# A change to a kernel

A Trainium2 kernel in Tile. Each change is traced through the code before it is run; then its result is given, and at the end why.

## The inputs

From the reference program:

~~~python
D_MODEL = 1024
BATCH = 1
SEQ = 1024
DEPTH = 1
HEAD_DIM = 64
HEADS_PER_GROUP = 4
DILATED_GROUPS = ((128, 1), (512, 4), (2048, 16))
N_ATTN_GROUPS = len(DILATED_GROUPS)
N_ATTN_HEADS = N_ATTN_GROUPS * HEADS_PER_GROUP
ATTN_WIDTH = N_ATTN_HEADS * HEAD_DIM
ATTN_OUT_WIDTH = HEADS_PER_GROUP * HEAD_DIM
BLOCK = 128
N_BUCKETS = 32
MAX_DISTANCE = 2048
NEG_INF = -1e30
SSM_GROUP = 16
SSM_WIDTH = 512
SSM_GROUPS = SSM_WIDTH // SSM_GROUP
SSM_STATE = 64
DT_MIN = 1e-3
DT_MAX = 1e-1
D_FF = 2816
EPS = 1e-6
IN_WIDTH = 3 * ATTN_WIDTH + SSM_WIDTH + 2 * D_MODEL
kernel_name = "hybrid_dilated_attn_s5_macaron"
~~~

The reference program's inputs, by name, type and shape:

~~~text
x: float32 [1, 1024, 1024]
ffn1_norm: float32 [1, 1024]
ffn1_w_gate: float32 [1, 1024, 2816]
ffn1_w_up: float32 [1, 1024, 2816]
ffn1_w_down: float32 [1, 2816, 1024]
mix_norm: float32 [1, 1024]
w_in: float32 [1, 1024, 4864]
gate_bias: float32 [1, 2048]
rel_bias_table: float32 [32, 12]
ssm_a_re: float32 [1, 32, 64]
ssm_a_im: float32 [1, 32, 64]
ssm_log_dt: float32 [1, 32]
ssm_b_re: float32 [1, 32, 64, 16]
ssm_b_im: float32 [1, 32, 64, 16]
ssm_c_re: float32 [1, 32, 16, 64]
ssm_c_im: float32 [1, 32, 16, 64]
ssm_d: float32 [1, 512]
ssm_w_glu: float32 [1, 512, 1024]
w_attn_branch: float32 [1, 256, 1024]
w_ssm_branch: float32 [1, 512, 1024]
w_out: float32 [1, 1024, 1024]
ffn2_norm: float32 [1, 1024]
ffn2_w_gate: float32 [1, 1024, 2816]
ffn2_w_up: float32 [1, 1024, 2816]
ffn2_w_down: float32 [1, 2816, 1024]
final_norm: float32 [1024]
~~~

## The kernel

This version passes the check below. Parts that the changes do not touch are left out, as marked.

~~~python
import math
from contextlib import ExitStack
import numpy as np
import concourse.bass as bass
import concourse.tile as tile
from concourse import mybir
from concourse._compat import with_exitstack
F32 = mybir.dt.float32
F32R = mybir.dt.float32r
I32 = mybir.dt.int32
AF = mybir.ActivationFunctionType
OP = mybir.AluOpType
AX = mybir.AxisListType
S = 1024
D = 1024
KD = 8
NT = 8
FF = 2816
NF = FF // 128
EPS = 1e-6
# ... lines 21 to 39 left out
def tile_layer(ctx: ExitStack, tc: tile.TileContext, w, out: bass.AP, taps=None):
    nc = tc.nc
    ctx.enter_context(tc.manual_schedule())
    consts = ctx.enter_context(tc.tile_pool(name="consts", bufs=1))
# ... lines 44 to 46 left out
    V, A, G, P = nc.vector, nc.scalar, nc.gpsimd, nc.tensor
    def bank(i):
        return ps.tile([128, 512], F32, name=f"bank{i}", tag=f"bank{i}")
    def slot(name, dt=F32):
        return sb.tile([128, 1024], dt, name=name, tag="g", bufs=41)
    def half_slot(name):
        return sb.tile([128, 512], F32, name=name, tag="h", bufs=15)
    def two(name):
        t = slot(name)
        return t[:, :512], t[:, 512:]
    def dt_(shape, name):
        return dram.tile(list(shape), F32, name=name)
    def split(hi, lo, src, scale=None, e=None):
        if scale is None:
            A.copy(out=hi, in_=src)
            (e or V).tensor_tensor(out=lo, in0=src, in1=hi.bitcast(F32), op=OP.subtract)
        else:
            A.activation(out=hi, in_=src, func=AF.Copy, scale=scale)
            V.scalar_tensor_tensor(lo, src, scale, hi.bitcast(F32), op0=OP.mult, op1=OP.subtract)
    pid = half_slot("pid")[:, :128]
    G.iota(pid, pattern=[[1, 128]], base=0, channel_multiplier=-1, allow_small_or_imprecise_dtypes=True)
    ident = consts.tile([128, 128], F32, name="ident")
    V.tensor_scalar(ident, pid, 0.0, None, op0=OP.is_equal)
    gains = consts.tile([128, 3, KD], F32, name="gains")
# ... lines 71 to 74 left out
    def load_to(n):
        while st["load"] < min(n, len(loads)):
            raws[st["load"]] = loads[st["load"]]()
            st["load"] += 1
    def pump(to):
        to = min(to, len(makes))
        while st["make"] < to:
            while st["pre"] < min(st["make"] + st["pre_ahead"], len(makes)):
                need, pre = makes[st["pre"]][:2]
                load_to(need)
                if pre:
                    pre()
                st["pre"] += 1
            units[st["make"]] = makes[st["make"]][2]()
            st["make"] += 1
            nx = makes[min(st["make"], len(makes) - 1)]
            load_to(nx[0] + min(st["rb"], nx[3]))
    def next_unit(ahead=None):
        n = st["use"]
        st["use"] += 1
        pump(n + 1 + (st["ahead"] if ahead is None else ahead))
        return units.pop(n)
    def pair(name):
        t = slot(name, F32R)
        return t[:, :512], t[:, 512:]
    def plain(dma):
        i = len(loads)
        def load():
            r = slot("wraw")
            dma(r)
            return r
        def make():
            hi, lo = slot("whi", F32R), slot("wlo", F32R)
            split(hi, lo, raws.pop(i), None, G)
            return hi, lo
        loads.append(load)
        makes.append((i + 1, None, make, 9))
    def small(src):
# ... lines 113 to 117 left out
        def make():
            p = pair("ap")
            split(p[0], p[1], raws.pop(i))
# ... lines 121 to 123 left out
    def cols(ap, c0, n=128):
        k = ap.shape[0] // 128
        src = ap.rearrange("(k p) c -> p k c", p=128)[:, :, c0:c0 + n]
        plain(lambda r: nc.sync.dma_start(out=r.rearrange("p (k c) -> p k c", k=k), in_=src))
    def mm3(pt, lhs, rhs, start, stop, more=False):
        P.matmul(pt, lhsT=lhs[0], rhs=rhs[0], start=start, stop=False, skip_group_check=more)
        P.matmul(pt, lhsT=lhs[0], rhs=rhs[1], start=False, stop=False, skip_group_check=more)
        P.matmul(pt, lhsT=lhs[1], rhs=rhs[0], start=False, stop=stop, skip_group_check=more)
    HALF = (slice(0, 512), slice(512, 1024))
    def proj(pt, u, rhs, off=0, step=128, k0=0, k1=None):
        n = len(rhs)
        for k in range(k0, n if k1 is None else k1):
            kk = slice(off + step * k, off + step * k + 128)
            mm3(pt, (u[0][:, kk], u[1][:, kk]), rhs[k], k == 0, k == n - 1)
# ... lines 138 to 144 stand in the diff
        if dve:
            V.tensor_tensor_reduce(o, x, x, 1.0, 0.0, OP.mult, OP.add, acc)
# ... lines 147 to 156 stand in the diff
            E.tensor_scalar(m, r, r, z, op0=OP.mult, op1=OP.mult)
            E.tensor_scalar(r, m, 1.5, r, op0=OP.add, op1=OP.mult)
    pend = []
    def settle(left=0):
        while len(pend) > left:
            pend.pop(0)()
    def norm_to(t):
        h, i = divmod(t, 4)
        V.tensor_scalar(XN[t], X[t], SS[h][:, 1, i:i + 1], None, op0=OP.mult)
    def rstd_first(h, i0, i1, E):
        y, r, m, _, z = (SS[h][:, i, i0:i1] for i in range(5))
        E.tensor_scalar(y, y, 1.0 / D, EPS, op0=OP.mult, op1=OP.add)
        E.tensor_scalar(z, y, -0.5, None, op0=OP.mult)
        E.tensor_scalar(r.bitcast(I32), y.bitcast(I32), -0.5, float(0x5F3759DF), op0=OP.mult, op1=OP.add)
        for _ in range(3):
            E.tensor_tensor(out=m, in0=r, in1=r, op=OP.mult)
            E.tensor_tensor(out=m, in0=m, in1=z, op=OP.mult)
            if E is V:
                E.scalar_tensor_tensor(r, m, 1.5, r, op0=OP.add, op1=OP.mult)
            else:
                E.tensor_scalar(m, m, 1.5, None, op0=OP.add)
                E.tensor_tensor(out=r, in0=m, in1=r, op=OP.mult)
    def norm_act(t):
        h, i = divmod(t, 4)
        A.activation(out=XN[t], in_=X[t], func=AF.Copy, scale=SS[h][:, 1, i:i + 1])
    def turned(h, k, b):
        pt = bank(b)
        for i in range(4):
# ... lines 185 to 256 stand in the diff
    def seven(ap, c0):
        c = {}
        def load(d2):
            def f():
                r = slot("wraw").rearrange("p (k c) -> p k c", k=4)
                src = ap[512 * d2:512 * d2 + 512, c0:c0 + 256].rearrange("(k p) c -> p k c", p=128)
                nc.sync.dma_start(out=r, in_=src)
                c[f"a1{d2 + 1}"], c[f"a2{d2 + 1}"] = r[:, :, :128], r[:, :, 128:]
                return None
            return f
        def comb(name, a, b, op, into=None):
            def f():
                o = c[into] if into else half_slot(name).rearrange("p (k c) -> p k c", k=4)
                V.tensor_tensor(out=o, in0=c[a], in1=c[b], op=op)
                c[name] = o
            return f
        pre = {"S2": (comb("S1", "a21", "a22", OP.add), comb("S2", "S1", "a11", OP.subtract)),
               "S3": (comb("S3", "a21", "a11", OP.subtract, "a21"),),
               "S4": (comb("S4", "a12", "S2", OP.subtract, "S2"),)}
        def make(name):
            def f():
                p = pair("wp")
                pv = [x.rearrange("p (k c) -> p k c", k=4) for x in p]
                split(pv[0], pv[1], c[name])
                if name == "S1":
                    del c["S1"]
                return p
# ... lines 284 to 286 left out
    def seven_units(ms):
# ... lines 288 to 290 left out
        for x, n in enumerate(FIRST):
            makes.extend((i + (j + 1 if x == 0 else len(us) + j + 1),) + m[2][n] + (min(x, 1) * 0,)
                         for j, m in enumerate(us))
        i = len(loads)
        for j, m in enumerate(us):
# ... lines 296 to 300 left out
    aD = dt_((NF // 2, 7, 128, 512), "aD")
    def ffn_units(i):
        g, u, d = (w[f"ffn{i}_w_{n}"][0] for n in ("gate", "up", "down"))
        ms = [seven(x, 256 * c) for c in range(NF // 2) for x in (g, u)]
        seven_units(ms)
        down_units(d, NF // 2, lambda n, c: small(aD[c, n]))
    MID = "in the middle of a product"
    def product(pt, a, b, new):
        for k in range(4):
            kk = slice(128 * k, 128 * k + 128)
            mm3(pt, (a[0][:, kk], a[1][:, kk]), b[k], new and k == 0, k == 3, not new)
            if k == 1:
                yield MID
# ... lines 314 to 316 left out
        def add(self, o, t, then=None):
# ... lines 318 to 327 left out
            while self:
                self.step()
    def sevens(H, second_half, n, banks, head_banks, spare, emit, each, scale=lambda m: None, freed=None):
        head = {}
        def keep(m, pt):
            s1 = half_slot("s1")
            if scale(m) is None:
                A.copy(out=s1, in_=pt)
            else:
                A.activation(out=s1, in_=pt, func=AF.Copy, scale=scale(m))
            return s1
        def plus(m, o, pt, t):
            if scale(m) is None:
# ... lines 341 to 355 stand in the diff
                next(second_half)
# ... lines 357 to 363 stand in the diff
        def used(m, name):
            if freed is not None and m == n - 1:
                del H[name]
                freed.append(name)
        def matrix(m):
            b0, b1, b2 = banks(m)
            if m in head:
                pa, s1 = head.pop(m)
                emit(m, (0, 0), pa, None)
            else:
                pa = bank(b0)
                yield from product(pa, next_unit(), H["b11"], True)
                used(m, "b11")
                s1 = keep(m, pa)
                yield
                px = bank(b1)
                yield from product(px, next_unit(), H["T2"], True)
                used(m, "T2")
                plus(m, s1, px, s1)
                yield
                yield from product(pa, next_unit(), H["b21"], False)
                used(m, "b21")
                emit(m, (0, 0), pa, None)
                yield
            py = bank(b2)
            yield from product(py, next_unit(), H["T1"], True)
            used(m, "T1")
# ... lines 391 to 393 left out
            pz = bank(b1)
            yield from product(pz, next_unit(), H["T3"], True)
            used(m, "T3")
            emit(m, (1, 1), pz, s2)
            yield
            yield from product(py, next_unit(), H["b22"], False)
            used(m, "b22")
            emit(m, (0, 1), py, s1)
            yield
            yield from product(pz, next_unit(), H["T4"], False)
            used(m, "T4")
            emit(m, (1, 0), pz, s1)
            yield
# ... lines 407 to 414 stand in the diff
        SG, late, AB, slow = {}, Stores(), {}, []
        def emit(m, blk, pt, sbf):
            c, up = divmod(m, 2)
            if not up:
                t = half_slot("sg")
                if sbf is None:
                    A.activation(out=t, in_=pt, func=AF.Silu)
                else:
                    V.tensor_tensor(out=t, in0=pt, in1=sbf, op=OP.add)
                    A.activation(out=t, in_=t, func=AF.Silu)
                SG[blk] = t
            else:
                t = SG.pop(blk)
# ... lines 428 to 434 left out
                if blk == (1, 0):
                    combine_left(c, dict(AB))
                    AB.clear()
        def combine_left(c, ab):
            def tt(o, a, b, op):
                def f():
                    if o == "S1":
                        ab["S1"], ab["S2"] = two("S12")
                    elif o not in ab:
                        ab[o] = half_slot(o)
                    G.tensor_tensor(out=ab[o], in0=ab[a], in1=ab[b], op=op)
                    store(o)
                return f
            def store(*names):
                late.extend((aD[c, LEFT.index(n)], ab[n]) for n in names)
            store((0, 0), (1, 0), (1, 1))
            slow.extend((tt("S1", (0, 1), (1, 1), OP.add), tt("S2", "S1", (0, 0), OP.subtract),
                         tt((0, 1), (0, 0), (0, 1), OP.subtract), tt("S4", (1, 0), "S2", OP.subtract)))
        def each():
# ... lines 454 to 460 stand in the diff
    LEFT = ((0, 0), (1, 0), "S2", "S1", "S4", (0, 1), (1, 1))
    def down_units(d, n, left):
        ev, od, t1 = {}, {}, {}
        def load(x, c, r):
            def f():
                x[c] = slot("wraw")
                nc.sync.dma_start(out=x[c], in_=d[128 * r:128 * r + 128, :])
            return f
        def tt(o, a, b, op):
            return lambda: G.tensor_tensor(out=o(), in0=a(), in1=b(), op=op)
        def t1_(c):
            def f():
                t1[c] = half_slot("T1")
                G.tensor_tensor(out=t1[c], in0=od[c][:, HALF[1]], in1=ev[c][:, HALF[0]], op=OP.subtract)
            return f
        for m in range(7):
            for c in range(n):
                def e(i, c=c):
                    return lambda: ev[c][:, HALF[i]]
                def o(i, c=c):
                    return lambda: od[c][:, HALF[i]]
                if m < 2:
                    loads.append(load((ev, od)[m], c, 2 * c + m))
                pre = {1: tt(e(1), o(1), e(1), OP.subtract), 2: tt(e(0), e(1), e(0), OP.add), 3: t1_(c),
                       4: tt(e(0), o(0), e(0), OP.subtract)}.get(m)
                raw = (e(0), o(0), e(0), lambda c=c: t1.pop(c), lambda c=c: od.pop(c)[:, HALF[1]], e(1),
                       lambda c=c: ev.pop(c)[:, HALF[0]])[m]
                def make(raw=raw):
                    p = pair("wp")
                    split(p[0], p[1], raw())
# ... lines 491 to 493 left out
    def down(n, src, scale, before, after, flag=None, tail=4):
        U1, U2, U4 = [{} for _ in range(3)]
        pts, late = {}, min(4, n - 1)
        def load_x_(h):
            for t in range(4 * h, 4 * h + 4):
                X[t] = slot("x")
                nc.sync.dma_start(out=X[t], in_=src(t))
        def onto(t, hh, v):
            V.scalar_tensor_tensor(X[t][:, HALF[hh]], v, scale, X[t][:, HALF[hh]], op0=OP.mult, op1=OP.add)
        def prod(m, side, new, tail, fin, first=None):
            U = {}
            def acc(c, i):
                wu, a = U[c]
                if new and c == 0:
                    pts[side, i] = bank(4 * side + i)
                tt = slice(128 * i, 128 * i + 128)
                mm3(pts[side, i], (a[0][:, tt], a[1][:, tt]), wu, new and c == 0, c == n - 1, not new)
            for c in range(n - tail):
                U[c] = next_unit(), next_unit()
                for i in range(4):
                    acc(c, i)
                del U[c]
# ... lines 516 to 518 left out
            for i in range(4):
                if first:
                    first(n - tail + i)
                for c in range(n - tail, n):
                    if i == 0:
                        U[c] = next_unit(), next_unit()
                    acc(c, i)
                fin(i, pts[side, i])
                yield
        def keep1(i, pt):
            U1[i], U2[i] = two("U")
            A.copy(out=U1[i], in_=pt)
        def keep(U):
            def f(i, pt):
                if i not in U:
                    U[i], U[i + 1] = two("U")
                V.tensor_tensor(out=U[i], in0=pt, in1=U1[i], op=OP.add)
# ... lines 536 to 539 left out
        def mix0(c):
            if c < 4:
                onto(c, 0, pts.pop((0, c)))
# ... lines 543 to 560 left out
        yield from prod(0, 0, True, 1, keep1)
        yield from prod(1, 0, False, 1, lambda i, pt: None)
        yield from prod(2, 1, True, 1, keep(U2))
        yield from prod(3, 1, False, 1, keep(U4), x0)
        yield from prod(4, 1, False, 4, end0, mix0)
        if flag is not None:
            flag.append(True)
        yield from prod(5, 0, True, 1, lambda i, pt: onto(4 + i, 1, pt), x1)
        yield from prod(6, 0, False, tail, end1, x1_done)
    def when(flag, gen):
        while not flag:
            yield
        yield from gen
    Ed = dt_((12, 128, 384), "Ed")
    def later(n, gen):
        for _ in range(n):
            yield
        yield from gen
    E1 = dt_((12, 384), "E1")
    def bias_tables():
        for g, d in enumerate(DIL):
            tab = consts.tile([4, NB], F32, name=f"tab{g}")
            A.dma_start(out=tab, in_=w["rel_bias_table"][:, 4 * g:4 * g + 4].rearrange("b h -> h b"),
                        allow_slow_non_contiguous=True)
            e = half_slot("e")[:4, :384]
            G.memset(e, NEG)
# ... lines 587 to 594 left out
            A.dma_start(out=E1[4 * g:4 * g + 4], in_=e)
            del e
            yield
        for _ in range(3):
            yield
        for h in range(12):
            A.dma_start(out=Ed[h], in_=E1[h:h + 1, :].to_broadcast([128, 384]))
            yield
    def bias_tile(g, hp):
# ... lines 604 to 607 left out
        if DIL[g] == 16:
            G.memset(t[64:128, :, 128:192], NEG)
# ... lines 610 to 623 left out
    def s5_base():
        zz = half_slot("z")
        z = [zz[:, 16 * i:16 * i + 16] for i in range(18)]
        zi = [zz[:, 288 + 16 * i:304 + 16 * i].bitcast(I32) for i in range(3)]
        lre, lim, ldt = z[0], z[1], z[2]
        raw = half_slot("raw")[:16, :384].rearrange("p (i x) -> p i x", i=3)
        A.dma_start(out=raw[:, 0], in_=w["ssm_a_re"][0].rearrange("(p a) n -> p (a n)", a=2))
        A.dma_start(out=raw[:, 1], in_=w["ssm_a_im"][0].rearrange("(p a) n -> p (a n)", a=2))
        ld = sb.tile([16, 2], F32, name="ld", tag="ld")
        A.dma_start(out=ld, in_=w["ssm_log_dt"][0].rearrange("(p a) -> p a", a=2))
        A.dma_start(out=DC, in_=w["ssm_d"][0].rearrange("(u p) -> p u", p=128), allow_slow_non_contiguous=True)
        bq = [half_slot("bq")[:, :256].rearrange("p (a c) -> p a c", c=16) for _ in range(2)]
        for i, nm in enumerate(("ssm_b_re", "ssm_b_im")):
            A.dma_start(out=bq[i], in_=bass.AP(tensor=w[nm].tensor, offset=w[nm].offset,
                                               ap=[[16, 128], [2048, 16], [1, 16]]))
        for _ in range(5):
            yield
        for a in range(2):
            nc.vector.tensor_copy(out=raw[:, 2, a * 64:(a + 1) * 64], in_=ld[:, a:a + 1].to_broadcast([16, 64]))
        yield
        pt = bank(7)
        for i in range(3):
            P.transpose(pt[:, i * 16:i * 16 + 16], raw[:, i, :], ident[:16, :16])
# ... lines 647 to 650 left out
        V = _Recorder(nc.vector, ops)
        ct = half_slot("ct")
        def tt(o, a, b, op):
            V.tensor_tensor(out=o, in0=a, in1=b, op=op)
        def rne(o, x, scale):
            V.tensor_scalar(o, x, scale, None, op0=OP.mult)
# ... lines 657 to 666 left out
        def exp_(o, x, k, r, t):
# ... lines 668 to 678 left out
            tt(k, k, t, OP.subtract)
# ... lines 680 to 709 left out
        V.tensor_scalar(c, c, 1.0, None, op0=OP.add)
        V.tensor_copy(out=zi[1], in_=k)
        V.tensor_scalar(zi[2], zi[1], 1, None, op0=OP.bitwise_and)
        V.tensor_copy(out=b1, in_=zi[2])
        V.tensor_scalar(zi[2], zi[1], 2, None, op0=OP.bitwise_and)
        ss, sc = z[12], z[13]
        V.tensor_copy(out=ss, in_=zi[2])
        tt(sc, ss, b1, OP.add)
        V.tensor_scalar(ss, ss, -1.0, 1.0, op0=OP.mult, op1=OP.add)
        V.tensor_scalar(z[14], sc, 1.0, None, op0=OP.is_ge)
        V.tensor_scalar(sc, sc, 3.0, None, op0=OP.is_lt)
# ... lines 721 to 743 left out
        tt(ci, ci, z[10], OP.subtract)
        V.reciprocal(out=den, in_=den)
        tt(cr, cr, den, OP.mult)
        tt(ci, ci, den, OP.mult)
        def cmul(o, a, b, shape):
# ... lines 749 to 755 left out
            tt(o[0], o[0], tv, OP.subtract)
# ... lines 757 to 789 left out
        V.tensor_copy(out=AIS[:, 1], in_=AW[:, 1, :, 0])
        V.tensor_reduce(out=DEL, in_=ident.rearrange("p (g c) -> p c g", c=16), axis=AX.X, op=OP.add)
# ... lines 792 to 806 left out
        for _ in range(4):
# ... lines 808 to 820 left out
    def s5_tile(ut):
# ... lines 822 to 834 left out
        W, CA = two("W"), slot("CA")
# ... lines 836 to 839 left out
        for o, X_, lo, sg in ((W, BB, 0, 1), (CAv, CT, 1, -1)):
# ... lines 841 to 869 left out
        V.tensor_copy(out=ks[:, 144:256], in_=pk[:, 16:128])
# ... lines 871 to 904 left out
        E = m12[:, 256:384].rearrange("p (i q k) -> p i q k", i=2, q=4)
        V.tensor_copy(out=E[:, :, :, 0:15], in_=Vr[:, :, :, 0:15, T5 - 1])
# ... lines 907 to 915 left out
        t2 = half_slot("t2")[:, :480].rearrange("p (q k m) -> p q k m", q=4, k=15)
# ... lines 917 to 929 left out
        pts = (bank(6), bank(7))
# ... lines 931 to 948 left out
    def s5_all():
        for ut in range(4):
            for _ in s5_tile(ut):
                late5.step()
                yield
        while len(saved) < 22:
            yield
        fetch(0, "vqk")
        late5.flush()
        done["s5"] = 4
# ... lines 959 to 970 left out
    def attention():
        I, SS, PP, EX = {}, {}, {}, {}
        def nk(it, b):
            return 256 if (it % 3 == 0 and b > 0) or (it % 3 == 1 and b % 2) else 128
        def scores(it, b):
# ... lines 976 to 981 left out
            pts = [t[:, 256 * (b % 2):256 * (b % 2) + n] for t in I["pts"]]
# ... lines 983 to 1082 left out
    def combine(hp):
# ... lines 1084 to 1100 left out
        V.tensor_tensor(out=nat(M, 4), in0=nat(R[0][:, 0], 4), in1=vw(R[1][:, 0], 4), op=OP.max)
        V.tensor_tensor(out=nat(M, 16), in0=nat(M, 16), in1=vw(R[2][:, 0], 16), op=OP.max)
        for g, d in enumerate(DIL):
            V.tensor_tensor(out=nat(Eg[:, g], d), in0=vw(R[g][:, 0], d), in1=nat(M, d), op=OP.subtract)
        A.activation(out=Eg, in_=Eg, func=AF.Exp)
# ... lines 1106 to 1108 left out
        V.tensor_tensor(out=nat(M, 4), in0=nat(R[0][:, 1], 4), in1=vw(R[1][:, 1], 4), op=OP.add)
        V.tensor_tensor(out=nat(M, 16), in0=nat(M, 16), in1=vw(R[2][:, 1], 16), op=OP.add)
        V.reciprocal(out=M, in_=M)
# ... lines 1112 to 1123 left out
        for g, d in enumerate(DIL):
            u, al = slot("uo"), slot("al")
# ... lines 1126 to 1134 left out
            G.tensor_tensor(out=o if g == 0 else al, in0=u, in1=al, op=OP.mult)
            yield
            if g:
                G.tensor_tensor(out=nat(o, d), in0=nat(o, d), in1=vw(al, d), op=OP.add)
            yield
        oT[hp] = (slot("ohi", F32R), slot("olo", F32R))
        split(oT[hp][0], oT[hp][1], o, 0.5)
        yield
    def att_all():
        while done["s5"] < 4:
            yield
        for _ in range(6):
            yield
        yield from attention()
    def att_sum(hp):
# ... lines 1150 to 1152 left out
        yield from combine(hp)
# ... lines 1154 to 1161 left out
    def project(H, second_half, freed):
        tiles, late = {}, Stores()
        def emit(m, blk, pt, t):
            n, i = MATS[m]
            j, h = blk
            if n == "g":
                gt, c = half_slot("gt"), 2 * i + j
                if t is None:
                    A.activation(out=gt, in_=pt, func=AF.Identity, bias=gbias[:, c:c + 1])
                else:
                    V.scalar_tensor_tensor(gt, pt, gbias[:, c:c + 1], t, op0=OP.add, op1=OP.add)
                late.add(Gd[c][:, HALF[h]], gt)
                return
            if h == 0 and j == 0:
                tiles[m, 0], tiles[m, 1] = slot("pr"), slot("pr")
            dst = tiles[m, j]
            if n == "u":
                dst = dst.rearrange("p (j m) -> p m j", j=T5)[:, 64 * h:64 * h + 64, ::-1]
                def nat(x):
                    return x.rearrange("p (m j) -> p m j", j=T5)
            else:
                d = DIL[i]
                r = 512 // d
                dst = (dst if d == 1 else t_order(dst, d))[:, r * h:r * h + r]
                def nat(x):
                    return x if d == 1 else x.rearrange("p (i r) -> p i r", r=d)
            if t is None:
                A.activation(out=dst, in_=nat(pt), func=AF.Copy, scale=0.125 if n == "q" else 1.0)
            elif n == "q":
                V.scalar_tensor_tensor(dst, nat(pt), 0.125, nat(t), op0=OP.mult, op1=OP.add)
            else:
                V.tensor_tensor(out=dst, in0=nat(pt), in1=nat(t), op=OP.add)
            if blk in ((0, 1), (1, 0)):
                if n == "u":
                    o, key = Ud[2 * i + j], ("u", 2 * i + j)
                else:
                    o, key = Pd[n][i + 3 * j], (n, i + 3 * j)
                late.add(o, tiles.pop((m, j)), lambda: saved.add(key))
        yield from sevens(H, second_half, len(MATS), lambda m: ((0, 1, 2), (3, 2, 0), (4, 0, 3), (5, 3, 1))[m] if m < HEADS
                          else tuple((3 * m + i) % 4 for i in range(3)), (0, 3, 4, 5), (2, 1, 6, 7),
                          emit, late.step, lambda m: 0.125 if MATS[m][0] == "q" else None, freed)
        late.flush()
# ... lines 1204 to 1206 left out
            def f(r):
                rv = r.rearrange("p (k a c) -> p k a c", k=4, a=2)
                for a in range(2):
                    nc.sync.dma_start(out=rv[:, :, a, :], in_=gl.rearrange("(k p) c -> p k c", p=128)
                                      [:, :, 512 * a + 128 * o:512 * a + 128 * o + 128])
# ... lines 1212 to 1220 left out
    def tanh_half(o, x):
        A.activation(out=o, in_=x, func=AF.Tanh, scale=0.5)
    def gated(o, pt, t):
        V.scalar_tensor_tensor(o, t, 1.0, pt, op0=OP.add, op1=OP.mult)
    ys = [[None] * 4, [None] * 4]
    def ssm_in(k):
        raw = slot("yr")
        nc.sync.dma_start(out=raw, in_=Yd[k])
        yield
        yield
        src = raw.rearrange("p (j m) -> p m j", j=T5)
        for h in range(2):
            p = ys[h][k] = pair("yp")
            pv = [x.rearrange("p (m j) -> p m j", j=T5) for x in p]
            split(pv[0], pv[1], src[:, 64 * h:64 * h + 64], None, G)
        yield
    def ssm_out():
        def gate(m):
            MS[m] = slot("gs")
            nc.sync.dma_start(out=MS[m], in_=Gd[8 + m])
        y2 = [[], []]
        for o in range(4):
            u = next_unit()
# ... lines 1244 to 1246 left out
            for h in range(2):
                pg = bank(h)
# ... lines 1249 to 1254 left out
            for h in range(2):
                pv = bank(2 + h)
# ... lines 1257 to 1260 left out
                p = pair("y2p")
                split(p[0], p[1], sg[h], 0.25)
                y2[h].append(p)
                yield
        for h in range(2):
            ys[h].clear()
        for m in range(8):
            if m % 2 == 0:
                ws = next_unit()
# ... lines 1270 to 1272 left out
            for h in range(2):
                pss = bank(2 * (m % 2) + h)
# ... lines 1275 to 1277 left out
                gated(MS[m][:, HALF[h]], pss, MS[m][:, HALF[h]])
                yield
    raw_m = [{} for _ in range(KD // 2)]
    def out_operands(wo):
        wr = {}
        def load(k):
            def f():
                wr[k] = slot("wraw")
                nc.sync.dma_start(out=wr[k], in_=wo[128 * k:128 * k + 128, :])
            return f
        def left(k, h):
            def make():
                p = pair("ap")
                split(p[0], p[1], raw_m[k // 2].pop((k % 2, h)))
                return p
            makes.append((len(loads), None, make, 9))
        def right(k, hh):
            def make():
                p = pair("wp")
                split(p[0], p[1], wr[k][:, HALF[hh]])
                if hh:
                    del wr[k]
                return p
            makes.append((len(loads), None, make, 9))
        for k in range(KD):
# ... lines 1303 to 1306 left out
        for k in range(KD):
            left(k, 1)
    def out_product(src, before, after, flag):
        W, L, pts = {}, {}, {}
        def load_x_(h):
            for t in range(4 * h, 4 * h + 4):
                X[t] = slot("x")
                nc.sync.dma_start(out=X[t], in_=src(t))
        def acc(hh, i, k):
            if k == 0:
                pts[hh, i] = bank(4 * hh + i if flag == [] else i)
            tt = slice(128 * i, 128 * i + 128)
            mm3(pts[hh, i], (L[k][0][:, tt], L[k][1][:, tt]), W[k, hh], k == 0, k == KD - 1)
        def done_(t, hh):
            V.tensor_tensor(out=X[t][:, HALF[hh]], in0=pts.pop((hh, t % 4)), in1=X[t][:, HALF[hh]], op=OP.add)
            (after if hh else before)(t, hh)
        tail = 2
        for k in range(KD):
            if k == 1:
                load_x_(0)
            W[k, 0], W[k, 1], L[k] = next_unit(), next_unit(), next_unit()
            if k < KD - tail:
                for hh in range(2):
                    for i in range(4):
                        acc(hh, i, k)
                    yield
                del L[k]
        for i in range(4):
            for hh in range(2):
                for k in range(KD - tail, KD):
                    acc(hh, i, k)
                done_(i, hh)
            yield
        L.clear()
        flag.append(True)
        for hh in range(2):
            tail = 4 if hh else 1
            for k in range(KD):
                if hh == 0:
                    L[k] = next_unit(2)
                    if k == 1:
                        load_x_(1)
                if k < KD - tail:
                    for i in range(4):
                        acc(hh, i, k)
                    del W[k, hh]
                    if hh:
                        del L[k]
                        pump(st["make"] + 1)
                    yield
            for i in range(4):
                for k in range(KD - tail, KD):
                    acc(hh, i, k)
                done_(4 + i, hh)
                if hh:
                    pump(st["make"] + 1)
                if hh or i == 3:
                    yield
            for k in range(KD - tail, KD):
                del W[k, hh]
    def attn_out():
        ga = {}
        def gate(m):
            ga[m] = slot("ga")
# ... lines 1371 to 1373 left out
        for m in range(8):
            if m % 4 == 0:
                wa = next_unit()
# ... lines 1377 to 1380 left out
            for h in range(2):
                pa = bank((2 * m + h) % 4)
                proj(pa, wa, [tuple(x[:, HALF[h]] for x in oT[i]) for i in range(2)], 128 * (m % 4), 512)
                g = raw_m[m // 2][m % 2, h] = gm[:, HALF[h]]
                gated(g, pa, g)
                G.tensor_tensor(out=g, in0=g, in1=ms[:, HALF[h]], op=OP.add)
            yield
    X1, X2 = dt_((8, 128, 1024), "X1"), dt_((8, 128, 1024), "X2")
    def run(main, *side, often=()):
        side = list(side)
        for x in main:
            for s in list(side):
                if (x != MID or s in often) and next(s, "end") == "end":
                    side.remove(s)
        return side
    pace = [2]
    def fast(gen):
        n = 0
        while True:
            n += pace[0]
            while n >= 8:
                n -= 8
                if next(gen, "end") == "end":
                    return
            yield
    def drain(side):
        while side:
            for s in list(side):
                if next(s, "end") == "end":
                    side.remove(s)
    def tile_of(ap):
        return lambda t: ap[t]
    xin = w["x"][0].rearrange("(t p) d -> t p d", p=128)
    def load_x(h):
        for i in range(4):
            X[4 * h + i] = slot("x")
            nc.sync.dma_start(out=X[4 * h + i], in_=xin[4 * h + i])
    load_x(0)
    nc.sync.dma_start(out=gains[:, 0], in_=w["ffn1_norm"][0].rearrange("(k p) -> p k", p=128),
                      allow_slow_non_contiguous=True)
    ffn_units(1)
# ... lines 1422 to 1429 stand in the diff
        gain_in(1, "mix_norm")
        gain_in(2, "ffn2_norm")
        G.dma_start(out=gbias, in_=w["gate_bias"][0].rearrange("(m p) -> p m", p=128), allow_slow_non_contiguous=True)
        yield
    def sq_first(t, hh):
        squares(t, HALF[hh], 3)
# ... lines 1436 to 1442 stand in the diff
                del X[t]
            pend.append(g)
            settle(1)
# ... lines 1446 to 1487 stand in the diff
    half0 = []
    drain(run(down(NF // 2, tile_of(xin), 0.5, *normed(X1), half0),
              when(half0, later(13, h_seven(0, 1, (4, 5, 6, 7), H)))))
    st.update(ahead=2, rb=3)
    pace[0] = 10
    freed = []
    def ssm_first(k):
        while len(freed) < k + 1:
# ... lines 1496 to 1502 stand in the diff
    pace[0] = 16
    side = run(ssm_out(), *side, often=(att,))
    drain(side)
    drain(run(attn_out()))
    oT.clear()
    H = {}
    half0 = []
    st.update(ahead=7, pre_ahead=2)
# ... lines 1511 to 1517 stand in the diff
        squares(t, HALF[hh], 3)
        V.tensor_tensor(out=X[t][:, HALF[hh]], in0=X[t][:, HALF[hh]], in1=fg[:, HALF[hh]], op=OP.mult)
    def to_out(t, hh):
        squares(t, HALF[hh], 0)
        h, i = divmod(t, 4)
        rstd(t, V if t > 3 else G)
        def g():
            r, o = SS[h][:, 1, i:i + 1], out[0, t * 128:(t + 1) * 128]
            A.activation(out=XN[t][:, HALF[1 - hh]], in_=X[t][:, HALF[1 - hh]], func=AF.Copy, scale=r)
            V.scalar_tensor_tensor(XN[t][:, HALF[hh]], X[t][:, HALF[hh]], r, fg[:, HALF[hh]],
                                   op0=OP.mult, op1=OP.mult)
            nc.sync.dma_start(out=o[:, HALF[hh]], in_=XN[t][:, HALF[hh]])
            A.dma_start(out=o[:, HALF[1 - hh]], in_=XN[t][:, HALF[1 - hh]])
        pend.append(g)
        settle(1 if t < 7 else 2)
    drain(run(down(NF // 2, tile_of(X2), 0.5, gain_first, to_out, tail=6)))
# ... lines 1534 to 1538 left out
def kernel(**inputs):
# ... lines 1540 to 1542 left out
    from concourse import mybir as _mybir
    from concourse.bass_utils import run_bass_kernel_spmd as _run
# ... lines 1545 to 1551 left out
    o = nc.dram_tensor("out_0_dram", (1, S, D), _mybir.dt.float32, kind="ExternalOutput").ap()
# ... lines 1553 to 1556 left out
~~~

## The check

Each version is built for the chip and then run in the instruction-level simulator with its race detector on. The run must end, and the outputs must be finite and agree with the reference within bounds. A version can fail by a data race, a semaphore race, a deadlock, NaN or inf, wrong values, a read of memory that it has not written, or a refusal by the build. The simulator fills memory that was never written with NaN and refuses most reads of bytes that still belong to an earlier tile. Tile gives a tile its slot at its first write; tiles of one tag take their slots in the order in which the code first writes them, while other ready work may be reordered; a deadlock over slots is found when the kernel is built.

## Change 1, to the kernel above

~~~diff
--- before.py
+++ after.py
@@ -138,7 +138,7 @@
     X, XN, SS = {}, {}, {}
     def squares(t, cs, i, dve=False):
         if t not in XN:
-            if t % 4 == 0:
+            if not any(u // 4 == t // 4 for u in XN):
                 SS[t // 4] = sb.tile([128, 5, 4], F32, name="ss", tag="ss", bufs=2)
             XN[t] = slot("xn")
         o, x, acc = XN[t][:, cs], X[t][:, cs], SS[t // 4][:, i, t % 4:t % 4 + 1]
@@ -147,10 +147,18 @@
         else:
             A.activation(out=o, in_=x, func=AF.Square, accum_out=acc)
         if i == 3:
-            (V if t > 3 else G).tensor_scalar(acc, acc, 1.0 / D, EPS, op0=OP.mult, op1=OP.add)
+            G.tensor_scalar(acc, acc, 1.0 / D, EPS, op0=OP.mult, op1=OP.add)
     def rstd(t, E):
         y, r, m, p, z = (SS[t // 4][:, i, t % 4:t % 4 + 1] for i in range(5))
         E.tensor_scalar(y, y, 1.0 / D, p, op0=OP.mult, op1=OP.add)
+        E.tensor_scalar(z, y, -0.5, None, op0=OP.mult)
+        E.tensor_scalar(r.bitcast(I32), y.bitcast(I32), -0.5, float(0x5F3759DF), op0=OP.mult, op1=OP.add)
+        for _ in range(3):
+            E.tensor_scalar(m, r, r, z, op0=OP.mult, op1=OP.mult)
+            E.tensor_scalar(r, m, 1.5, r, op0=OP.add, op1=OP.mult)
+    def rstd_one(t, E):
+        y, r, m, _, z = (SS[t // 4][:, i, t % 4:t % 4 + 1] for i in range(5))
+        E.tensor_scalar(y, y, 1.0 / D, EPS, op0=OP.mult, op1=OP.add)
         E.tensor_scalar(z, y, -0.5, None, op0=OP.mult)
         E.tensor_scalar(r.bitcast(I32), y.bitcast(I32), -0.5, float(0x5F3759DF), op0=OP.mult, op1=OP.add)
         for _ in range(3):
@@ -185,72 +193,90 @@
             P.transpose(pt[:, i * 128:(i + 1) * 128], XN[4 * h + i][:, k * 128:(k + 1) * 128], ident)
         return pt
     def h_seven(h, gi, banks, H, pts=None):
-        def put(name, k, f, e=None):
-            p = pair(name)
-            split(p[0], p[1], f, None, e)
-            H[name][k] = p
         F = H.setdefault("F", {})
-        def first_blocks(k):
-            F["T1", k], F["T4", k] = two("F1")
+        def pair_of(n, k):
+            H[n][k] = p = pair(n)
+            return p
+        def from_bank(n, k, pt, row):
+            p, g = pair_of(n, k), gains[:, gi, row:row + 1]
+            A.activation(out=p[0], in_=pt, func=AF.Copy, scale=g)
+            return lambda: V.scalar_tensor_tensor(p[1], pt, g, p[0].bitcast(F32), op0=OP.mult, op1=OP.subtract)
+        def from_raw(n, k, f):
+            p = pair_of(n, k)
+            A.copy(out=p[0], in_=f)
+            return lambda: V.tensor_tensor(out=p[1], in0=f, in1=p[0].bitcast(F32), op=OP.subtract)
+        def raw(n, k):
+            if (n, k) not in F:
+                F[n, k // 2 * 2], F[n, k // 2 * 2 + 1] = two("F")
+            return F[n, k]
+        def whole(k, pt):
+            return from_bank(("b11", "b21")[k // 4], k % 4, pt, k)
+        def keep_raw(k, pt):
+            A.activation(out=raw(("T3", "T4")[k // 4], k % 4), in_=pt, func=AF.Copy, scale=gains[:, gi, k:k + 1])
         if h == 0:
             settle()
             H.update({n: [None] * 4 for n in ("b11", "b21", "b22", "T1", "T2", "T3", "T4")})
-            for k in range(KD):
-                n = ("b11", "b21")[k // 4]
-                pt = pts[k] if pts else turned(h, k, banks[k % len(banks)])
-                H[n][k % 4] = hi, lo = pair(n)
-                A.activation(out=hi, in_=pt, func=AF.Copy, scale=gains[:, gi, k:k + 1])
-                if not pts:
-                    if k < 4:
-                        first_blocks(k)
-                    A.activation(out=F[("T1", "T4")[k // 4], k % 4], in_=pt, func=AF.Copy, scale=gains[:, gi, k:k + 1])
-                V.scalar_tensor_tensor(lo, pt, gains[:, gi, k:k + 1], hi.bitcast(F32), op0=OP.mult, op1=OP.subtract)
-                if k % 2:
-                    yield
+            if pts:
+                for k in range(4):
+                    whole(k, pts[k])()
+                for k in range(3):
+                    keep_raw(k, pts[k])
+                yield
+                k7 = turned(h, 7, 2)
+                lo7 = whole(7, k7)
+                lo7()
+                keep_raw(3, pts[3])
+                yield
+                lo6 = whole(6, pts[6])
+                keep_raw(7, k7)
+                lo6()
+                keep_raw(6, pts[6])
+                yield
+                los = [whole(k, pts[k]) for k in (4, 5)]
+                for f in los:
+                    f()
+                for k in (4, 5):
+                    keep_raw(k, pts[k])
+            else:
+                for k in range(KD):
+                    pt = turned(h, k, banks[k % len(banks)])
+                    lo = whole(k, pt)
+                    keep_raw(k, pt)
+                    lo()
+                    if k % 2:
+                        yield
             for i in range(4):
                 del XN[i]
             return
-        t2 = [slot("t2") for _ in range(2)]
-        T2 = [t2[k // 2][:, HALF[k % 2]] for k in range(4)]
-        def tt(e, o, a, b, op=OP.subtract):
-            e.tensor_tensor(out=o, in0=a, in1=b, op=op)
-        if gi == 0:
-            for k in range(4):
-                first_blocks(k)
-            for n, o in (("b11", "T1"), ("b21", "T4")):
-                for k in range(4):
-                    hi, lo = H[n][k]
-                    tt(G, F[o, k], hi.bitcast(F32), lo.bitcast(F32), OP.add)
-                yield
         settle()
         for k in range(4):
-            g1 = gains[:, gi, k:k + 1]
-            F["T3", k], F["b22", k] = two("F2")
             p1, p2 = (turned(h, 4 * j + k, banks[(2 * k + j) % len(banks)]) for j in range(2))
-            A.activation(out=F["b22", k], in_=p2, func=AF.Copy, scale=gains[:, gi, 4 + k:5 + k])
-            V.scalar_tensor_tensor(F["T1", k], p1, g1, F["T1", k], op0=OP.mult, op1=OP.subtract)
-            tt(V, T2[k], F["b22", k], F["T1", k])
-            put("T2", k, T2[k])
-            V.scalar_tensor_tensor(F["T3", k], p1, g1, F["b22", k], op0=OP.mult, op1=OP.subtract)
+            b22 = from_bank("b22", k, p2, 4 + k)
+            V.scalar_tensor_tensor(raw("T1", k), p1, gains[:, gi, k:k + 1], F["T3", k], op0=OP.mult, op1=OP.subtract)
+            V.scalar_tensor_tensor(raw("T2", k), p2, gains[:, gi, 4 + k:5 + k], F["T1", k], op0=OP.mult, op1=OP.subtract)
+            T2 = from_raw("T2", k, F["T2", k])
             if k == 3:
                 for i in range(4, 8):
                     del XN[i]
             yield
+            b22()
+            T2()
+            yield
         H["go"] = True
-        yield
         for k in range(4):
-            put("T1", k, F["T1", k])
-            put("T3", k, F["T3", k])
-            del F["T1", k], F["T3", k]
-            tt(V, F["T4", k], F["T4", k], T2[k])
-        yield
-        del t2, T2
-        for i in range(2):
-            for k in (2 * i, 2 * i + 1):
-                put("b22", k, F["b22", k])
-                put("T4", k, F["T4", k])
-                del F["b22", k], F["T4", k]
-            yield
+            lo = from_raw("T1", k, F["T1", k])
+            V.tensor_tensor(out=F["T3", k], in0=F["T3", k], in1=F["T2", k], op=OP.subtract)
+            lo()
+            yield
+        for k in range(4):
+            lo = from_raw("T3", k, F["T3", k])
+            V.tensor_tensor(out=F["T4", k], in0=F["T4", k], in1=F["T2", k], op=OP.subtract)
+            lo()
+            yield
+        for k in range(4):
+            from_raw("T4", k, F["T4", k])()
+            yield
+        F.clear()
     HEADS = 4
     FIRST = ("a11", "a12", "S2")
     SEVEN = ("a11", "S2", "a12", "S1", "S3", "S4", "a22")
@@ -341,15 +367,19 @@
                 V.tensor_tensor(out=o, in0=pt, in1=t, op=OP.add)
             else:
                 V.scalar_tensor_tensor(o, pt, scale(m), t, op0=OP.mult, op1=OP.add)
+        def stepped(gen):
+            for x in gen:
+                next(second_half, None)
+                yield x
         def first(ms):
             for m in ms:
                 pa = bank(head_banks[m])
-                yield from product(pa, next_unit(), H["b11"], True)
+                yield from stepped(product(pa, next_unit(), H["b11"], True))
                 head[m] = (pa, keep(m, pa))
                 next(second_half, None)
                 yield
             for m in ms:
-                yield from product(head[m][0], next_unit(), H["b21"], False)
+                yield from stepped(product(head[m][0], next_unit(), H["b21"], False))
                 next(second_half, None)
                 yield
             while "go" not in H:
@@ -357,7 +387,7 @@
                 yield
             for m in ms:
                 px = bank(spare[m])
-                yield from product(px, next_unit(), H["T2"], True)
+                yield from stepped(product(px, next_unit(), H["T2"], True))
                 plus(m, head[m][1], px, head[m][1])
                 next(second_half, None)
                 yield
@@ -407,8 +437,8 @@
         yield from first(range(HEADS))
         for m in range(n):
             for x in matrix(m):
+                next(second_half, None)
                 if x != MID:
-                    next(second_half, None)
                     each()
                 yield x
     def gate_up(H, second_half):
@@ -454,7 +484,7 @@
             if slow:
                 slow.pop(0)()
             late.step()
-        yield from sevens(H, second_half, NF, lambda m: (0, 2, 4) if m % 2 == 0 else (1, 3, 5), (0, 1, 6, 7), (4, 2, 3, 5), emit, each)
+        yield from sevens(H, second_half, NF, lambda m: (0, 2, 4) if m % 2 == 0 else (1, 3, 5), (7, 0, 1, 6), (4, 2, 3, 5), emit, each)
         while slow:
             slow.pop(0)()
         late.flush()
@@ -1422,8 +1452,9 @@
     mixer_units()
     out_units()
     ffn_units(2)
+    load_to(2)
+    load_x(1)
     load_to(HEADS)
-    load_x(1)
     def gain_in(i, nm):
         G.dma_start(out=gains[:, i], in_=w[nm][0].rearrange("(k p) -> p k", p=128), allow_slow_non_contiguous=True)
     def other_gains():
@@ -1436,7 +1467,7 @@
     def normed(keep, norm=norm_to):
         def f(t, hh):
             squares(t, HALF[hh], 0)
-            rstd(t, V if t > 3 else G)
+            rstd(t, G)
             nc.sync.dma_start(out=keep[t], in_=X[t])
             def g():
                 norm(t)
@@ -1446,42 +1477,49 @@
         return sq_first, f
     H = {}
     ALL = slice(0, D)
-    pts = [bank(k) for k in range(KD)]
+    pts = [bank(k) for k in range(KD - 1)]
     def turn_first(i):
-        for k in range(KD):
-            P.transpose(pts[k][:, i * 128:(i + 1) * 128], XN[i][:, k * 128:(k + 1) * 128], ident)
+        for k, pt in enumerate(pts):
+            P.transpose(pt[:, i * 128:(i + 1) * 128], XN[i][:, k * 128:(k + 1) * 128], ident)
     squares(0, ALL, 0)
-    rstd_first(0, 0, 1, V)
+    rstd_one(0, V)
     norm_to(0)
     turn_first(0)
     squares(1, ALL, 0)
-    rstd_first(0, 1, 2, G)
+    rstd_one(1, G)
     for t in (2, 3):
         squares(t, ALL, 0)
     norm_act(1)
     turn_first(1)
-    rstd_first(0, 2, 4, V)
-    norm_to(2)
-    norm_act(3)
+    for t in (2, 3):
+        rstd_one(t, V)
+        norm_to(t)
+        turn_first(t)
     for i in range(4):
         del X[i]
-    turn_first(2)
-    turn_first(3)
     pump(1)
-    for i, _ in enumerate(h_seven(0, 0, None, H, pts)):
-        if i in (1, 3):
-            pump(1 + (i + 1) // 2)
-    del pts
+    start = h_seven(0, 0, None, H, pts)
+    next(start)
+    pump(3)
+    for t in (4, 5):
+        squares(t, ALL, 0, True)
     def late_half():
-        for t in range(4, 8):
-            squares(t, ALL, 0, t & 1)
+        next(start)
+        yield
+        next(start)
+        pump(4)
+        for t in (6, 7):
+            squares(t, ALL, 0)
+        yield
+        next(start, None)
+        yield
         rstd_first(1, 0, 4, V)
         yield
         for t in range(4, 8):
             (norm_to, norm_act)[t % 2](t)
             del X[t]
-        for _ in range(1):
-            yield
+        yield
+        yield
         yield from h_seven(1, 0, (2, 3, 4, 5), H)
     drain(run(gate_up(H, late_half()), later(30, other_gains()), later(40, bias_tables()), later(50, s5_base())))
     H = {}
@@ -1496,7 +1534,7 @@
             yield
         yield from ssm_in(k)
     att = fast(att_all())
-    side = run(project(H, later(0, h_seven(1, 1, (1, 2, 6, 7), H)), freed), s5_all(),
+    side = run(project(H, later(6, h_seven(1, 1, (1, 2, 6, 7), H)), freed), s5_all(),
                att, att_sum(0), att_sum(1),
                *(ssm_first(k) for k in range(4)),
                often=(att,))
@@ -1511,7 +1549,7 @@
     drain(run(out_product(tile_of(X1), *normed(X2, norm_act), half0),
               when(half0, later(9, h_seven(0, 2, (4, 5, 6, 7), H)))))
     st.update(ahead=4, rb=4, pre_ahead=2)
-    drain(run(gate_up(H, later(1, h_seven(1, 2, (2, 3, 4, 5), H)))))
+    drain(run(gate_up(H, later(7, h_seven(1, 2, (2, 3, 4, 5), H)))))
     fg = slot("fgain")
     A.dma_start(out=fg, in_=w["final_norm"][None, :].to_broadcast([128, D]))
     def gain_first(t, hh):
~~~

### Trace

1. Hunks in diff order.
 - `squares`: the `SS` allocation condition changes (tag `ss`, bufs 2), and the i==3 affine moves to G.
 - `rstd_one`: new, on [128,1] columns of `SS`.
 - `h_seven`: rewritten. Raw copies go in `F` (tag `g`), pairs in `H`, and some lo parts are deferred across a yield.
 - `sevens`: `stepped` advances `second_half` at MID too, and so does the matrix loop.
 - `gate_up`: head banks become (7,0,1,6).
 - Loads: `load_to(2)`, `load_x(1)`, `load_to(HEADS)`.
 - `normed`: `rstd` always on G.
 - Start: seven `pts` banks, per-tile norms, and the rest of `h_seven(0,...)` moved into `late_half`.
 - `later(0)` becomes `later(6)` in project; `later(1)` becomes `later(7)` in the last gate_up.

2. `SS`. At t=0 no key of `XN` has u//4==0, so `SS[0]` is made; t=1..3 find u=0. At t=4, `XN` holds 0..3 with quotient 0, so `SS[1]` is made; 5..7 reuse it. Groups are deleted whole (`for i in range(4): del XN[i]`, and 4..7 at k==3), so each later phase allocates afresh. Two buffers cover two halves. Closed.

3. `rstd_one` operands. y is column 0, written by `squares(t, ALL, 0)`; r, m and z are written before they are read. It has no read of column 3 (`p`), which nothing writes in the first phase; that is why `rstd` itself could not serve. The operands are SBUF, legal for V and G. The Trainium skill ("VectorE: DVE Perf Modes") says a same-engine read-after-write through a pointer scalar is read stale when two consecutive DVE ops have no semaphore between them. Tile tracks these accesses and emits the waits. `rstd_first(1,0,4,V)` reads all four columns of `SS[1]`: t=4,5 are written before gate_up, t=6,7 in `late_half` step 2, and rstd in step 4. Closed.

4. G for `acc` and `rstd`. Each GpSimd core works on its own partitions and the operands are same-partition SBUF columns. V's later `rstd` in `to_out` reads `p` from G, a tracked cross-engine dependency. Closed.

5. Algebra of `h_seven`. Half 0 keeps `F[T3]=b11` and `F[T4]=b21`. Half 1 gives T1 = b12 − b11, then T2 = b22 − T1. Afterwards T3 = b11 − T2 = b11 − b22 + b12 − b11 = b12 − b22, the old value, and T4 = b21 − T2, also the old value. `F[T3]` is overwritten only after T1 was computed. T3's hi and lo are made in the following loop, after the overwrite, and T4's likewise. Every `raw` key has a writer: keep_raw(0..3) fill T3 0..3; keep_raw(7), (6), (4), (5) fill T4 3, 2, 0, 1. Each V instruction has one PSUM input at most. Closed.

6. Initial banks. `pts` holds banks 0..6. Stage 1, before gate_up, does whole 0..3 and keep 0..2. Stage 2 calls `turned(h, 7, 2)`: does bank 2 still have a reader of `pts[2]`? Its whole and keep are both in stage 1, so the readers precede. The list still references that tile in Python. Does a reference block the reuse? In `matrix`, `pz = bank(b1)` is made while the local `px = bank(b1)` still exists, and that works, so release follows accesses, not names. Then keep(3) reads bank 3, which nobody has retaken.

7. Calls of `late_half` in the first gate_up. Each product gives one MID and one end.
 - m=0 MID: stage 2 (k7, keep 3).
 - m=0 end: stage 3 (6, 7), `pump(4)`, squares 6 and 7.
 - m=1 MID: stage 4 (blocks 4, 5), `XN[0..3]` deleted; `next(start, None)` absorbs the end.
 - m=1 end: rstd. m=2 MID: norms. m=2 end: empty.
 - m=3 MID: the last empty yield is passed and half 1's k=0 runs.

 The count is checked: yields follow stage 2, stage 3, stage 4, rstd and norms, then one more, so call 7 enters `h_seven(1)`.
 Head banks: m=0 bank 7 (never used by `pts`); m=1 bank 0 and m=2 bank 1 (read out in stage 1); m=3 bank 6 (last read in stage 3, at m=0 end). Half 1's k=0 takes banks 2, 3, whose last readers are in calls 2 and 1; k=1 takes 4, 5, read in call 3. All readers come earlier in program order.

8. Are the blocks there when the products read them? b11 is all in stage 1. b21 is finished at call 3, and its first product starts after call 8. Half 1's call j is call 6+j. k=0..3 take j=1..8; "go" and T1[0] come at j=9, call 15 (m=3 b21 MID). T1[3] is at j=12, T3[3] at 16, T4[3] at 20. After b21 j=10; after the four T2 products j=18. Matrix 0 starts with T1 (ready), then T3 (ready), and the T4 product is last, past j=20. No `None` is indexed.

9. Project, `later(6)`. Again call 7 is m=3 b11 MID, so the same table holds. New risk: p2 is now read by `b22()` after a yield, and p2 for k=1 and k=3 lies in bank 7, which `s5_tile` takes with `pts = (bank(6), bank(7))`. Can s5 step between? k=1 is calls 9 and 10, the MID and end of m=0 b21; k=3 is calls 13 and 14, MID and end of m=2. `run` steps at MID only members of `often`, which is `(att,)`, and `att_all` yields while `done["s5"] < 4`. So s5 never comes between. The even delay of 6 gives this.

10. The half-1 transposes now fall about three s5 steps later than before. Whether `s5_tile` holds bank 6 or 7 over those steps depends on omitted lines (its yields up to line 931), so nothing is concluded. Spare banks 6 and 7 were already taken by the T2 products of m=2,3 a few steps later.

11. Last gate_up, `later(7)`: half-1 call j is call 7+j; "go" at call 16, the last b21 end. T2 runs to call 24, when T3 is complete (j=16 is call 23) and T4[0] done; T4[3] is call 27. Matrix 0's T4 product is its fourth, so it comes after. No side generator runs. Spare banks (4,2,3,5) are used after k=3's lo at call 15. Closed.

12. Tag `g`. Start: X4..7 4, XN0..3 4, b11/b21 8, F 4, XN4..7 4 = 24, plus about 8 raws and 4 units = 36 of 41, as far as the printed lines show. In half 1: b11/b21 8 + T2 4 + b22 4 + F 8 = 24, rising to about 28 as T1, T3, T4 replace F. The old peak was near 30 (F1 4, F2 4, t2 2 and pairs). No growth at the peak. The exact prefetch depth is in omitted lines.

13. Load order: two weight raws, X4..7, then the other two. X4..7 are written before `squares(4)`. `load_to` is monotone, so the moved call repeats nothing. `gains` 0 is loaded earlier.

14. Weighing: no certain fault. The riskiest access is the deferred read of bank 7 by `b22()` beside the s5 generator; `(x != MID or s in often)` with the even delay closes it. What remains open is the unseen s5 bank use and slot depth, either of which would show as a deadlock. The forecast is a pass.

Verdict before the run: it passes the check (chance of passing: 80 in 100).

### Result

The version passed the check.

## Why change 1 passed

A near version read memory that it had not written, or went out of bounds:

~~~text
RuntimeError: Attempt to read data for sbuf tensor F_279 (id: 57) accessed memory that's uninitialized
~~~

From that version to this one:

~~~diff
--- before.py
+++ after.py
@@ -207,6 +207,6 @@
             return lambda: V.tensor_tensor(out=p[1], in0=f, in1=p[0].bitcast(F32), op=OP.subtract)
         def raw(n, k):
-            if k % 2 == 0:
-                F[n, k], F[n, k + 1] = two("F")
+            if (n, k) not in F:
+                F[n, k // 2 * 2], F[n, k // 2 * 2 + 1] = two("F")
             return F[n, k]
         def whole(k, pt):
@@ -228,5 +228,4 @@
                 keep_raw(3, pts[3])
                 yield
-                raw("T4", 0), raw("T4", 2)
                 lo6 = whole(6, pts[6])
                 keep_raw(7, k7)
~~~

`raw` both allocates and looks up, and each `two("F")` tile serves an even/odd pair of blocks. The start visits the T4 blocks out of order: `keep_raw(7, k7)` fills `F["T4", 3]`, then `keep_raw(6, pts[6])` fills `F["T4", 2]`. The guard `if (n, k) not in F` lets the first visit, odd or even, create the pair, and `k // 2 * 2` finds its base. The second visit therefore returns the other half of the same tile.

The near version allocated whenever `k % 2 == 0`. Its preallocation `raw("T4", 0), raw("T4", 2)` let block 3 be written, but `keep_raw(6, ...)` called `raw("T4", 2)` again and rebound both `F["T4", 2]` and `F["T4", 3]` to a fresh tile. Block 3's data stayed in the dropped tile, and the new second half had no writer. The likely reader is `V.tensor_tensor(out=F["T4", k], in0=F["T4", k], in1=F["T2", k], op=OP.subtract)` at k = 3. The message names an `F` tile and uninitialized memory, not the instruction. `F["T4", 0]` was also rebound, harmlessly, since blocks 4 and 5 were both written afterwards.

The deciding rule comes from the code: a repeated lookup must not allocate again. The message confirms that the bytes lacked a write.

The trace in hindsight. The forecast was right. Step 5 came nearest: it lists the writers of T4 blocks 3, 2, 0, 1, but never runs `raw` in that order to see which tile each write reaches. Step 14 ranked bank 7 as the main risk instead.

Step 12 leaves its assumption unstated: "rising to about 28 as T1, T3, T4 replace F" holds only if a slot is freed after its last access. `F.clear()` follows the last T4 pair, so 28 pair tiles and 8 F tiles are named together, 36. The printed code does not show that a name holds a slot, and bank 2 is retaken while `pts` still names its old tile, which speaks against it. "No growth at the peak" thus rests on the release rule that step 6 inferred.

The recounted call tables of steps 7, 8, 9 and 11 hold. Step 6 inferred when a bank is released; steps 10 and 12 rested on left-out lines. The pass settles their doubts about S5 banks and slots for the build and simulator only; a chip was not run.

To carry over. When a helper allocates a shared tile for a pair of blocks and the visiting order changes, run it in the new order and check that each later lookup returns the tile that holds the earlier write.
